# A change to a kernel

A Trainium2 kernel in Tile. Each change is traced through the code before it is run; then its result is given, and at the end why.

## The inputs

From the reference program:

~~~python
D_MODEL = 1024
BATCH = 1
SEQ = 512
DEPTH = 1
HEAD_DIM = 64
N_Q_HEADS = 8
N_KV_HEADS = 2
GQA_GROUP = N_Q_HEADS // N_KV_HEADS
D_ATTN = N_Q_HEADS * HEAD_DIM
D_KV = N_KV_HEADS * HEAD_DIM
N_CONV_GROUPS = 8
D_CONV = D_MODEL - D_ATTN
D_MIX = D_ATTN + D_CONV
D_IN = D_ATTN + 2 * D_KV + 3 * D_CONV
WINDOW = 128
BLOCK = 128
CONV_WIDTH = 3
D_FF = 2816
ROPE_THETA = 10000.0
EPS = 1e-6
N_MOD = 6
DEPTH_2 = 2
N_MIXERS = 2
CHUNK = 64
RMS_EPS = 1e-6
RWKV_HEAD = 64
RWKV_HEADS = D_MODEL // RWKV_HEAD
DECAY_LORA = max(32, int(round(1.8 * D_MODEL ** 0.5 / 32)) * 32)
A_LORA = max(32, int(round(1.8 * D_MODEL ** 0.5 / 32)) * 32)
GATE_LORA = max(32, int(round(0.6 * D_MODEL ** 0.8 / 32)) * 32)
GN_EPS = 64e-5
N_SHIFT_MIX = 6
SGU_BLOCK = 128
D_SGU = D_MODEL
SGU_GROUPS = 8
SGU_GROUP_DIM = D_SGU // SGU_GROUPS
LN_EPS = 1e-5
D_FF_2 = -(-8 * D_MODEL // (3 * 256)) * 256
N_A = (DEPTH_2 + 1) // N_MIXERS + (0 if N_MIXERS == 2 else 0)
N_B = DEPTH_2 // N_MIXERS
def setup_inputs(seed=0):
    out = dict(first_inputs(seed))
    for name, value in second_inputs(seed + 1).items():
        if name != "x":
            out[name + "_2"] = value
    return out
def setup_inputs(seed=0):
    import zlib
    import numpy as np
    out = dict(_drawn_inputs(seed))
    spreads = {}
    factors = {'attn_sinks': 3.502, 'ffn_conv_b': 6.948, 'sgu_b_in_2': 4.075, 'sgu_ln_b_2': 7.987}
    for name, (base, spread) in spreads.items():
        noise = np.random.default_rng([zlib.crc32(name.encode()), seed]).standard_normal(out[name].shape)
        drawn = base * np.exp(spread * noise) if base else spread * noise
        out[name] = __import__('jax').numpy.asarray(drawn.astype(out[name].dtype))
    for name, factor in factors.items():
        out[name] = (out[name] * factor).astype(out[name].dtype)
    return out
~~~

## The kernel

This version passes the check below. Parts that the changes do not touch are left out, as marked.

~~~python
import math
from contextlib import ExitStack
import numpy as np
import concourse.bass as bass
import concourse.tile as tile
from concourse import mybir
F32 = mybir.dt.float32
F32R = mybir.dt.float32r
I32 = mybir.dt.int32
AF = mybir.ActivationFunctionType
ALU = mybir.AluOpType
AX = mybir.AxisListType
P = 128
T = 512
NB = 4
D = 1024
KD = 8
FF = 2816
# ... lines 19 to 29 left out
C_ID = 0
# ... lines 31 to 68 left out
def build(ctx, tc, I, out):
    nc = tc.nc
    V, S, G, TE = nc.vector, nc.scalar, nc.gpsimd, nc.tensor
    cst = ctx.enter_context(tc.tile_pool(name="cst", bufs=1))
    padp = ctx.enter_context(tc.tile_pool(name="padp", bufs=8))
    sml = ctx.enter_context(tc.tile_pool(name="sml", bufs=6))
    pmm = ctx.enter_context(tc.tile_pool(name="pmm", bufs=4, space=bass.MemoryType.PSUM))
# ... lines 76 to 78 left out
    def open_region(name, nbig, raw=4, hl=5):
        x = ExitStack()
        reg["x"] = x
        reg["big"] = x.enter_context(tc.tile_pool(name=f"big{name}", bufs=nbig, reuse_waits="tile"))
        reg["wp"] = x.enter_context(tc.tile_pool(name=f"wp{name}", bufs=hl, reuse_waits="tile"))
# ... lines 84 to 86 left out
    def T2(name, dt=F32, shape=None):
        return reg["big"].tile(shape or [P, T], dt, tag="t", name=name)
    def PM(name, shape=None):
        return pmm.tile(shape or [P, T], F32, tag="mm", name=name)
    def PS(name, shape=None):
        return psm.tile(shape or [P, T], F32, tag="sm", name=name)
    def PQ(name, shape=None):
        return pqm.tile(shape or [P, T], F32, tag="pq", name=name)
    def small(name, n, bufs=None):
        return sml.tile([P, n], F32, tag=f"s{n}", name=name)
    colsf = cst.tile([P, NCOL], F32, name="cols")
    nc.sync.dma_start(out=colsf, in_=I["cols"])
    con = cst.tile([P, C_END], F32, name="con")
    nc.scalar.dma_start(out=con, in_=I["consts"])
    ident = con[:, C_ID : C_ID + P]
    posi = T2("posi", I32)
    nc.scalar.dma_start(out=posi, in_=I["positions"].to_broadcast([P, T]))
    ones = cst.tile([P, P], F32, name="ones")
# ... lines 105 to 115 stand in the diff
        o = COL[name] + i
        return colsf[:, o : o + 1]
    def split(src, name):
        hi = T2(name + "h", F32R)
        lo = T2(name + "l", F32R)
        S.copy(hi, src)
        V.tensor_tensor(out=lo, in0=src, in1=hi, op=ALU.subtract)
        return hi, lo
    def wchunk(W, k0, nk, c0, ncol, name, rows=P):
        raw = reg["wp"].tile([P, nk, ncol], F32, tag="raw", name=name + "r", bufs=reg["raw"])
        w = max(ncol, P)
        hi = reg["wp"].tile([P, nk, w], F32R, tag="hi", name=name + "h")
        lo = reg["wp"].tile([P, nk, w], F32R, tag="lo", name=name + "l")
        if rows == P:
            src = W[k0 * P : (k0 + nk) * P, c0 : c0 + ncol].rearrange("(k p) c -> p k c", p=P)
            nc.sync.dma_start(out=raw, in_=src)
        else:
            nc.sync.dma_start(out=raw[:rows, 0, :], in_=W[k0 : k0 + rows, c0 : c0 + ncol])
        if w > ncol:
            G.memset(hi[:, :, ncol:].bitcast(F32), 0.0)
            G.memset(lo[:, :, ncol:].bitcast(F32), 0.0)
        S.copy(hi[:rows, :, :ncol], raw[:rows])
        V.tensor_tensor(out=lo[:rows, :, :ncol], in0=raw[:rows], in1=hi[:rows, :, :ncol], op=ALU.subtract)
        return hi, lo
    def dense(hs, W, c0, name, ncol=256, k0=0, swap=False):
        nk = len(hs)
        nm = max(1, ncol // P)
        if swap:
            pss = [PM(f"{name}p{m}", [P, 2, 256]) for m in range(2)]
        else:
            pss = [PM(f"{name}p{m}") for m in range(nm)]
        if swap:
            ws = [wchunk(W, k0 + kc, 4, c0, ncol, f"{name}w{kc}") for kc in range(0, nk, 4)]
            for b in range(NB):
                o = pss[b // 2][:, b % 2, :]
                bs = slice(b * P, (b + 1) * P)
                for k in range(nk):
                    hh, hl = hs[k]
                    wh, wl = ws[k // 4]
# ... lines 155 to 158 left out
        for kc in range(0, nk, 4):
            n = min(4, nk - kc)
            wh, wl = wchunk(W, k0 + kc, n, c0, ncol, f"{name}w{kc}")
            for m in range(nm):
                ms = slice(m * P, (m + 1) * P)
                for k in range(n):
                    hh, hl = hs[kc + k]
                    first, last = kc + k == 0, kc + k == nk - 1
# ... lines 167 to 170 left out
    HALF = (slice(0, 256), slice(256, 512))
    def dense_multi(specs, post, name, halves=False, pre=None):
        pss = [[PM(f"{name}{i}p{m}") for m in range(2)] for i in range(len(specs))]
        ws = {}
        nk = len(specs[0][0])
        def block(i, kc, sl):
            hs, W, c0, k0 = specs[i]
            n = min(4, nk - kc)
            if (i, kc) not in ws:
                ws[i, kc] = wchunk(W, (k0 + kc) % (W.shape[0] // P), n, c0, 256, f"{name}w{i}{kc}")
            wh, wl = ws[i, kc]
            for m in range(2):
                ms = slice(m * P, (m + 1) * P)
                o = pss[i][m][:, sl]
                for k in range(n):
                    hh, hl = hs[kc + k]
                    TE.matmul(o, wl[:, k, ms], hh[:, sl], start=kc + k == 0, stop=False)
                    TE.matmul(o, wh[:, k, ms], hl[:, sl], start=False, stop=False)
                    TE.matmul(o, wh[:, k, ms], hh[:, sl], start=False, stop=kc + k == nk - 1)
                if kc + n == nk:
                    post(i, m, pss[i][m], sl)
        if halves:
            for sl in HALF:
                for i in range(len(specs)):
                    for kc in range(0, nk, 4):
                        block(i, kc, sl)
        else:
            for kc in range(0, nk, 4):
                if pre:
# ... lines 200 to 254 stand in the diff
    modT = cst.tile([P, 48], F32, name="modT")
    ada = I["ada_w"]
    def ada_chunk(g, nv=5, merge=True):
        ps = PQ(f"psada{g}", [P, 2])
        raws = []
        for kk in range(4):
            raw = reg["big"].tile([P, 2, 256], F32, tag="ada", name=f"ada{g}_{kk}", bufs=10)
            nc.sync.dma_start(out=raw, in_=ada[kk * 256 : (kk + 1) * 256, g * 256 : (g + 1) * 256].rearrange("(k p) c -> p k c", p=P))
            raws.append(raw)
        va = reg["big"].tile([P, 256], F32, tag="adav", name=f"adav{g}", bufs=2)
        vb = reg["big"].tile([P, 256], F32, tag="adab", name=f"adab{g}", bufs=2)
        for k in range(KD):
            src, ck = raws[k // 2][:, k % 2, :], cact[:, k : k + 1]
            on_v = (k + 1) * nv // KD > k * nv // KD
            if on_v and k == (KD - 1) // nv:
                V.tensor_scalar(out=va, in0=src, scalar1=ck, scalar2=None, op0=ALU.mult)
            elif on_v:
                V.scalar_tensor_tensor(out=va, in0=src, scalar=ck, in1=va, op0=ALU.mult, op1=ALU.add)
            elif k == 0:
                S.activation(out=vb, in_=src, func=AF.Copy, scale=ck)
            else:
                vc = reg["big"].tile([P, 256], F32, tag="adac", name=f"adac{g}{k}", bufs=2)
                S.activation(out=vc, in_=src, func=AF.Copy, scale=ck)
                G.tensor_tensor(out=vb, in0=vb, in1=vc, op=ALU.add)
        if merge:
            V.tensor_tensor(out=va, in0=va, in1=vb, op=ALU.add)
        for q in range(2):
            TE.matmul(ps[:, q : q + 1], va[:, q * P : (q + 1) * P], ones[:, 0:1], start=True, stop=merge)
            if not merge:
                TE.matmul(ps[:, q : q + 1], vb[:, q * P : (q + 1) * P], ones[:, 0:1], start=False, stop=True)
        V.tensor_tensor(out=modT[:, g * 2 : (g + 1) * 2], in0=ps, in1=colsf[:, COL["ada_b"] + 2 * g : COL["ada_b"] + 2 * g + 2], op=ALU.add)
    SH1, SC1, G1, SH2, SC2, G2 = range(6)
    def mod(i, k):
# ... lines 288 to 306 stand in the diff
        ada_chunk(q, 4, False)
        qs = slice(2 * q, 2 * q + 2)
# ... lines 309 to 315 stand in the diff
    G.tensor_tensor(out=ang, in0=ang, in1=con[:, C_INV : C_INV + 1].to_broadcast([P, T]), op=ALU.mult)
    V.tensor_scalar(out=n_, in0=ang, scalar1=1.0 / TWO_PI, scalar2=con[:, C_INV + 2 : C_INV + 3], op0=ALU.mult, op1=ALU.add)
    V.tensor_scalar(out=n_, in0=n_, scalar1=MAGIC, scalar2=-MAGIC, op0=ALU.add, op1=ALU.add)
    src = ang
    for cw in (CW1, CW2, CW3, CW4):
        S.activation(out=u_, in_=n_, func=AF.Copy, scale=cw)
        G.tensor_tensor(out=t_, in0=src, in1=u_, op=ALU.subtract)
        src = t_
    V.tensor_scalar(out=t_, in0=t_, scalar1=con[:, C_INV + 3 : C_INV + 4], scalar2=3.1415925, op0=ALU.add, op1=ALU.min)
    V.tensor_scalar(out=t_, in0=t_, scalar1=-3.1415925, scalar2=None, op0=ALU.max)
    S.activation(out=n_, in_=t_, func=AF.Sin, scale=con[:, C_INV + 1 : C_INV + 2])
# ... lines 327 to 330 left out
    w_in = I["w_in"]
    def rope(ps, bias, name, scale=None):
        xq = T2(name + "x")
        S.activation(out=xq, in_=ps, func=AF.Identity, bias=bias)
# ... lines 335 to 338 left out
        V.tensor_tensor(out=xq, in0=xq, in1=ctab, op=ALU.mult)
        G.tensor_tensor(out=rt, in0=rt, in1=stab, op=ALU.mult)
        V.tensor_tensor(out=xq, in0=xq, in1=rt, op=ALU.add)
# ... lines 342 to 358 left out
        t_ = T2(f"kd{g}")
# ... lines 360 to 362 left out
    ps = PS("vtp", [P, NB, P])
# ... lines 364 to 370 left out
    V.tensor_scalar(out=nsink, in0=sinkb, scalar1=-1.0, scalar2=None, op0=ALU.mult)
    amask = con[:, C_MAT : C_MAT + 256]
    ssa = cst.tile([P, 2, NB], F32, name="ssa")
    yat = [T2(f"yat{n}", shape=[P, 8, 64]) for n in range(NB)]
    def attn_scores(n, g):
        nk = 256 if n else 128
# ... lines 377 to 390 left out
        V.scalar_tensor_tensor(out=nm, in0=mx, scalar=-1.0, in1=nsink[:, 4 * g : 4 * g + 4], op0=ALU.mult, op1=ALU.min)
        es = small(f"es{n}{g}", 4)
        V.tensor_tensor(out=es, in0=sk, in1=nm, op=ALU.add)
# ... lines 394 to 398 left out
        S.activation(out=es, in_=es, func=AF.Exp)
        V.tensor_tensor(out=den, in0=den, in1=es, op=ALU.add)
# ... lines 401 to 416 left out
        V.tensor_tensor(out=y, in0=yp, in1=den.unsqueeze(2).to_broadcast([P, 4, 64]), op=ALU.mult)
        jk = T2("jk", shape=[P, 4, 64])
        S.activation(out=jk, in_=y, func=AF.Square, accum_out=ssa[:, g, n : n + 1])
# ... lines 420 to 428 left out
    def pad_tile(name, npad):
        t_ = padp.tile([P, 516], F32, tag="pad", name=name)
        if npad:
            G.memset(t_[:, 0:npad], 0.0)
        return t_
# ... lines 434 to 441 left out
    for cg in range(2):
        attn_step()
        pss = dense(hs, w_in, 768 + cg * 256, f"gb{cg}")
# ... lines 445 to 450 left out
        pss = dense(hs, w_in, 1792 + cg * 256, f"xs{cg}")
        cv = []
        for m in range(2):
# ... lines 454 to 459 left out
            V.scalar_tensor_tensor(out=t_, in0=pt[:, 0:T], scalar=col("conv_w", j), in1=t_, op0=ALU.mult, op1=ALU.add)
            cv.append(t_)
        attn_step()
        pss = dense(hs, w_in, 1280 + cg * 256, f"gc{cg}")
        for m in range(2):
            j = 2 * cg + m
            V.scalar_tensor_tensor(out=cv[m], in0=pss[m], scalar=col("b_in", 10 + j), in1=cv[m], op0=ALU.add, op1=ALU.mult)
            mmacc(cacc, cv[m], j == 0)
            ycv.append(cv[m])
        for g in range(2):
            ada_chunk(8 + 2 * cg + g)
    attn_step()
    attn_step()
    ysp = [None] * 8
    def mix_norm(kc):
        if kc == 0:
            R = bcast(rstd(cacc, 512, 1e-6, "rc"), "Rc")
            for k in range(4):
# ... lines 478 to 513 stand in the diff
            fs = []
            for f in range(f0, f1, 2):
                gt = []
                def ev(i, m, ps, sl):
                    if sl.stop < T:
                        return
                    if i == 0:
                        gt.append(act(ps, f + m))
                    else:
                        V.tensor_tensor(out=gt[m], in0=ps, in1=gt[m], op=ALU.mult)
                        fs.append(split(gt[m], f"{name}f{f + m}"))
                if f == 0:
                    dense_multi([(hs, Wg, go, 0), (hs, Wu, uo, 0)], ev, f"{name}a", halves=True)
                else:
                    dense_multi([(hs, Wg, go + f * P, 0)], ev, f"{name}g{f}")
# ... lines 529 to 539 stand in the diff
        t_ = T2(f"gt{f}")
        V.tensor_scalar(out=t_, in0=gp[:, 2 : 2 + T], scalar1=col("ffn_conv_w", 44 + f), scalar2=col("ffn_conv_b", f), op0=ALU.mult, op1=ALU.add)
        V.scalar_tensor_tensor(out=t_, in0=gp[:, 1 : 1 + T], scalar=col("ffn_conv_w", 22 + f), in1=t_, op0=ALU.mult, op1=ALU.add)
        V.scalar_tensor_tensor(out=t_, in0=gp[:, 0:T], scalar=col("ffn_conv_w", f), in1=t_, op0=ALU.mult, op1=ALU.add)
        S.activation(out=t_, in_=t_, func=AF.Silu)
        return t_
    def act_silu(ps, f):
# ... lines 547 to 590 stand in the diff
    ydr = nc.dram_tensor("yspill", (KD, P, T), F32).ap()
    gdr = nc.dram_tensor("gspill", (2, P, T), F32).ap()
    BS = 32
    NBK = P // BS
    NP_ = 16 * NBK
    dgt = nc.dram_tensor("dg", (4, NBK, 16, BS, BS), F32).ap()
    dtt = nc.dram_tensor("dt", (4, 2, NBK, 16, BS, BS), F32).ap()
    wr = I["rwkv_w_rkv_2"]
    nka = cst.tile([P, 8], F32, name="nka")
    V.tensor_scalar(out=nka, in0=colsf[:, COL["rwkv_k_a_2"] : COL["rwkv_k_a_2"] + 8], scalar1=-1.0, scalar2=1.0, op0=ALU.mult, op1=ALU.add)
    rks = cst.tile([P, 8, 2], F32, name="rks")
    for a in range(2):
        V.tensor_scalar(out=rks[:, :, a], in0=colsf[:, COL["rwkv_r_k_2"] : COL["rwkv_r_k_2"] + 8], scalar1=con[:, C_SEL + a : C_SEL + a + 1], scalar2=None, op0=ALU.mult)
    mnegs = cst.tile([P, 64], F32, name="mnegs")
    bons = cst.tile([P, 64], F32, name="bons")
    facs = cst.tile([P, 32], F32, name="facs")
# ... lines 607 to 609 left out
    rwa = rwx.enter_context(tc.tile_pool(name="rwa", bufs=1))
    inx = ExitStack()
    mxp = inx.enter_context(tc.tile_pool(name="mxp", bufs=1))
    reg["wp"] = inx.enter_context(tc.tile_pool(name="wpb", bufs=2))
    reg["raw"] = 3
    def R2(pool, tag, name, bufs=1, dt=F32, shape=None):
        return pool.tile(shape or [P, T], dt, tag=tag, name=name, bufs=bufs)
    def split_to(src, hi, lo, eng):
        S.copy(hi, src)
        eng.tensor_tensor(out=lo, in0=src, in1=hi, op=ALU.subtract)
# ... lines 620 to 622 left out
        t_ = R2(mxp, "xx", f"xx{k}", 8)
        G.tensor_tensor(out=t_, in0=hp_[k][:, 0:T], in1=hp_[k][:, 1 : 1 + T], op=ALU.subtract)
# ... lines 625 to 632 left out
    def kr_group(m_, w, g, dst, name):
        pss = dense(m_, w, g * 256, f"{name}{g}")
# ... lines 635 to 641 left out
    def prep(j, pool, sfx):
# ... lines 643 to 663 left out
        S.activation(out=sg[:, :, 1:], in_=v4(pw), func=AF.Sigmoid, bias=col("rwkv_w0_2", j))
        at = R2(rwa, "at", f"at{j}")
        pa = lora(1, ma, f"pa{j}")
        S.activation(out=at, in_=pa, func=AF.Sigmoid, bias=col("rwkv_a0_2", j))
        kk = R2(rwa, "kk", f"kk{j}")
        V.tensor_scalar(out=kk, in0=kj, scalar1=col("rwkv_k_k_2", j), scalar2=None, op0=ALU.mult)
        sq = R2(rwa, "sq", f"sq{j}")
        S.activation(out=sq, in_=kk, func=AF.Square)
# ... lines 672 to 675 left out
        V.tensor_tensor(out=dd, in0=sg, in1=sg[:, :, 64:65].to_broadcast([P, NB, 129]), op=ALU.subtract)
        e1 = pad5(f"e1{j}")
        e2 = pad5(f"e2{j}")
        S.activation(out=e1, in_=dd, func=AF.Exp, scale=-RE)
        S.activation(out=e2, in_=dd, func=AF.Exp, scale=RE)
        k2 = R2(rwa, "k2", f"k2{j}")
        V.tensor_scalar(out=k2, in0=at, scalar1=col("rwkv_k_a_2", j), scalar2=nka[:, j : j + 1], op0=ALU.mult, op1=ALU.add)
        V.tensor_tensor(out=k2, in0=k2, in1=kj, op=ALU.mult)
        V.tensor_tensor(out=at, in0=kk, in1=at, op=ALU.mult)
        rk = R2(rwa, "rk", f"rk{j}")
        V.tensor_tensor(out=rk, in0=rj, in1=k2, op=ALU.mult)
        ps = PQ(f"psn{j}", [P, 2, NB, 2])
# ... lines 688 to 692 left out
        V.tensor_scalar(out=mneg, in0=ps[:, 0].rearrange("p a b -> p (a b)"), scalar1=1e-24, scalar2=-1.0, op0=ALU.max, op1=ALU.mult)
# ... lines 694 to 698 left out
        be = R2(pool, "be" + sfx, f"be{j}", 4 if not sfx else 2, shape=[P, NB, P])
        kh = R2(pool, "kh" + sfx, f"kh{j}", 4 if not sfx else 2, shape=[P, NB, P])
        for hf in range(2):
            hs_ = slice(2 * hf, 2 * hf + 2)
            V.tensor_tensor(out=arl[hf][:, :, 0, :], in0=v4(kk)[:, hs_, :], in1=e1[:, hs_, 0:P], op=ALU.mult)
        V.tensor_tensor(out=be, in0=v4(at), in1=e2[:, :, 1:], op=ALU.mult)
        st.update(ar=arl, be=be, kh=kh, fac=facs[:, 4 * j : 4 * j + 4], mneg=mneg, bon=bon)
        pst[j] = st
        n2 = []
        for a in range(2):
# ... lines 709 to 716 left out
            for n in range(NBK):
                bs = slice(BS * n, BS * n + BS)
# ... lines 719 to 722 left out
        for hf in range(2):
            hs_ = slice(2 * hf, 2 * hf + 2)
            V.tensor_tensor(out=arl[hf][:, :, 1, :], in0=v4(rj)[:, hs_, :], in1=e1[:, hs_, 1:], op=ALU.mult)
        V.tensor_tensor(out=kh, in0=v4(k2), in1=e2[:, :, 1:], op=ALU.mult)
        V.tensor_tensor(out=st["fac"][:, 0:3], in0=e1[:, 0:3, P], in1=e2[:, 1:4, 0], op=ALU.mult)
# ... lines 728 to 755 left out
        lo, hi = slice(0, 64), slice(64, 128)
# ... lines 757 to 791 left out
    def chain(j):
# ... lines 793 to 818 left out
        nxt = score_a(0)
        yield
        for ch in range(NB):
# ... lines 822 to 841 left out
            if ch < NB - 1:
                nxt = score_a(ch + 1)
# ... lines 844 to 875 left out
        V.tensor_scalar(out=va, in0=mv[:, :, 1], scalar1=64e-5, scalar2=None, op0=ALU.add)
        rs = small(f"rs{j}", 8)
        G.tensor_tensor(out=rs, in0=va, in1=mhalf, op=ALU.pow)
        yield
        V.tensor_tensor(out=yv, in0=yv, in1=mv[:, :, 0:1].to_broadcast([P, 8, 64]), op=ALU.subtract)
        V.tensor_tensor(out=yv, in0=yv, in1=rs.unsqueeze(2).to_broadcast([P, 8, 64]), op=ALU.mult)
        G.tensor_tensor(out=Y, in0=Y, in1=gw.unsqueeze(1).to_broadcast([P, NB, P]), op=ALU.mult)
# ... lines 883 to 887 left out
        V.tensor_tensor(out=yv, in0=yv, in1=bv, op=ALU.add)
# ... lines 889 to 892 left out
        S.activation(out=yt_, in_=pt, func=AF.Identity, bias=col("rwkv_gn_b_2", j))
# ... lines 894 to 907 left out
    def mid(c, w, ncol, c0, name, m_):
# ... lines 909 to 911 left out
    t_ = R2(mxp, "ev", "tw", 2)
    S.activation(out=t_, in_=pw, func=AF.Tanh)
# ... lines 914 to 916 left out
    t_ = R2(mxp, "ev", "ta", 2)
# ... lines 918 to 922 left out
    def dense_rest():
# ... lines 924 to 928 left out
        for i_, (c0, nc_) in enumerate(((0, 128), (128, 32))):
# ... lines 930 to 935 left out
        for g in range(4):
            pss = dense(mv_, wr[2], g * 256, f"rv{g}", swap=True)
# ... lines 938 to 952 left out
    rwp = rwpx.enter_context(tc.tile_pool(name="rwp", bufs=2))
# ... lines 954 to 963 left out
    def ahead(b):
        p, sx = (rwp, "B") if b == 2 else (rwa, "")
# ... lines 966 to 979 left out
    for i_ in range(2):
        t_ = T2(f"tg{i_}")
        nc.sync.dma_start(out=t_, in_=gdr[i_])
        mg.append(split(t_, f"mg{i_}"))
    ysp = []
    for j in range(KD):
        g2h, g2l = wchunk(I["rwkv_g2_2"], 0, 1, j * P, P, f"g2_{j}")
        g3h, g3l = wchunk(I["rwkv_g2_2"], 128, 1, j * P, P, f"g3_{j}", rows=32)
        pg = PM(f"pg{j}")
        for i_, (rows, wh, wl, mm) in enumerate(((128, g2h, g2l, mg[0]), (32, g3h, g3l, mg[1]))):
            TE.matmul(pg, wl[:rows, 0, :], mm[0][:rows], start=i_ == 0, stop=False)
            TE.matmul(pg, wh[:rows, 0, :], mm[1][:rows], start=False, stop=False)
            TE.matmul(pg, wh[:rows, 0, :], mm[0][:rows], start=False, stop=i_ == 1)
        yl = T2(f"yl{j}")
# ... lines 994 to 1055 stand in the diff
    wsn = [T2(f"wsn{q}", shape=[P, 4, P]) for q in range(2)]
    for q in range(2):
        nc.scalar.dma_start(out=wsn[q], in_=I["sgu_ws_2"][q * 4 : (q + 1) * 4].rearrange("g i j -> i g j"))
        ps = PS(f"wsp{q}", [P, 4, P])
        for g in range(4):
# ... lines 1061 to 1071 stand in the diff
    bsb = rowb(I["sgu_bs_2"].flatten(), "bsb")
    vv = [[T2(f"sv{b}{q}") for q in range(2)] for b in range(NB)]
    def sgu_v(gs):
        ws = [[wchunk(w_s, kc, 4, 1024 + g * 256, 256, f"sv{g}w{kc}") for kc in (0, 4)] for g in gs]
        pss = [[PM(f"sv{g}p{m}", [P, 2, 256]) for m in range(2)] for g in gs]
        for b in range(NB):
            bs = slice(b * P, (b + 1) * P)
            for i, g in enumerate(gs):
                o = pss[i][b // 2][:, b % 2, :]
                for k in range(KD):
                    hh, hl = hs[k]
                    wh, wl = ws[i][k // 4]
                    TE.matmul(o, hh[:, bs], wl[:, k % 4, :], start=k == 0, stop=False)
                    TE.matmul(o, hl[:, bs], wh[:, k % 4, :], start=False, stop=False)
                    TE.matmul(o, hh[:, bs], wh[:, k % 4, :], start=False, stop=k == KD - 1)
# ... lines 1087 to 1093 left out
    for b in range(NB):
# ... lines 1095 to 1098 left out
        V.bn_aggr(out=mv, in_=st6)
        V.tensor_scalar(out=mv[:, 1:2], in0=mv[:, 1:2], scalar1=1e-5, scalar2=None, op0=ALU.add)
        rs = small(f"lrs{b}", 1)
        G.tensor_tensor(out=rs, in0=mv[:, 1:2], in1=mhalf[:, 0:1], op=ALU.pow)
        for q in range(2):
            V.tensor_scalar(out=vv[b][q], in0=vv[b][q], scalar1=mv[:, 0:1], scalar2=rs, op0=ALU.subtract, op1=ALU.mult)
            V.tensor_tensor(out=vv[b][q], in0=vv[b][q], in1=lnw[q], op=ALU.mult)
            G.tensor_tensor(out=vv[b][q], in0=vv[b][q], in1=lnb[q], op=ALU.add)
    ut = []
    for g in range(4):
        pss = dense(hs, w_s, g * 256, f"su{g}")
        for m in range(2):
            t_ = T2(f"su{2 * g + m}")
            S.activation(out=t_, in_=pss[m], func=AF.Gelu, bias=col("sgu_b_in_2", 2 * g + m))
            ut.append(t_)
    ysp = []
    for g in range(8):
        ps = PS(f"sps{g}", [P, NB, P])
        for b in range(NB):
            TE.matmul(ps[:, b, :], vv[b][g // 4][:, (g % 4) * P : (g % 4 + 1) * P], wst_[g // 4][:, g % 4, :], start=True, stop=True)
        t_ = T2(f"sgt{g}", shape=[P, NB, P])
        V.tensor_tensor(out=t_, in0=ps, in1=bsb[g // 4][:, (g % 4) * P : (g % 4 + 1) * P].unsqueeze(1).to_broadcast([P, NB, P]), op=ALU.add)
        tf = t_.rearrange("p a b -> p (a b)")
# ... lines 1122 to 1131 stand in the diff
]
_KEEP = {"positions", "attn_sinks", "rwkv_gn_w_2"}
def host_arrays(inputs):
    arrays = {}
    for name in _INS:
        a = np.ascontiguousarray(inputs[name])
        if a.dtype.kind in "iu":
            a = a.astype(np.int32)
        if a.ndim > 1 and a.shape[0] == 1 and name not in _KEEP:
# ... lines 1141 to 1147 stand in the diff
def kernel(**inputs):
    import concourse.bacc as _bacc
    from concourse.bass_utils import run_bass_kernel_spmd as _run
# ... lines 1151 to 1159 stand in the diff
~~~

## The check

Each version is built for the chip and then run in the instruction-level simulator with its race detector on. The run must end, and the outputs must be finite and agree with the reference within bounds. A version can fail by a data race, a semaphore race, a deadlock, NaN or inf, wrong values, a read of memory that it has not written, or a refusal by the build. The simulator fills memory that was never written with NaN and refuses most reads of bytes that still belong to an earlier tile. Tile gives a tile its slot at its first write; tiles of one tag take their slots in the order in which the code first writes them, while other ready work may be reordered; a deadlock over slots is found when the kernel is built.

## Change 1, to the kernel above

~~~diff
--- before.py
+++ after.py
@@ -105,11 +105,14 @@
     V.memset(ones, 1.0)
     mhalf = cst.tile([P, 8], F32, name="mhalf")
     V.memset(mhalf, -0.5)
-    xT = []
-    for k in range(KD):
-        t_ = T2(f"x{k}")
-        nc.sync.dma_start(out=t_, in_=I["xt"][k * P : (k + 1) * P, :])
-        xT.append(t_)
+    xk = []
+    for b in range(NB):
+        row = []
+        for c in range(2):
+            t_ = T2(f"x{b}{c}")
+            nc.sync.dma_start(out=t_, in_=I["x"][b * P : (b + 1) * P, c * 512 : (c + 1) * 512])
+            row.append(t_)
+        xk.append(row)
     cact = cst.tile([P, 8], F32, name="cact")
     S.activation(out=cact, in_=colsf[:, COL["c"] : COL["c"] + 8], func=AF.Silu)
     def col(name, i=0):
@@ -200,55 +203,86 @@
                     pre(kc)
                 for i in range(len(specs)):
                     block(i, kc, slice(0, T))
-    class SumSq:
-        def __init__(self, name, n=KD):
-            self.name, self.n, self.acc, self.last = name, n, T2(name + "acc"), None
-        def add(self, k, src, sl):
-            if k == 0:
-                S.activation(out=self.acc[:, sl], in_=src[:, sl], func=AF.Square)
-                return
-            sq = T2("sq")
-            S.activation(out=sq[:, sl], in_=src[:, sl], func=AF.Square)
-            if k < self.n - 1:
-                G.tensor_tensor(out=self.acc[:, sl], in0=self.acc[:, sl], in1=sq[:, sl], op=ALU.add)
-            else:
-                self.last = sq
-        def total(self, sl):
-            w = (sl.stop - sl.start) // P
-            ps = PS(self.name + "s", [P, w])
-            for b in range(w):
-                bs = slice(sl.start + b * P, sl.start + (b + 1) * P)
-                TE.matmul(ps[:, b : b + 1], self.acc[:, bs], ones[:, 0:1], start=True, stop=False)
-                TE.matmul(ps[:, b : b + 1], self.last[:, bs], ones[:, 0:1], start=False, stop=True)
-            return ps
-        def rstd(self, sl, d, eps):
-            w = (sl.stop - sl.start) // P
-            v = small(self.name + "v", w)
-            V.tensor_scalar(out=v, in0=self.total(sl), scalar1=1.0 / d, scalar2=eps, op0=ALU.mult, op1=ALU.add)
-            return rpow(v, self.name + "r", w)
+    def rpow(v, name, n=NB):
+        r = small(name, n)
+        G.tensor_tensor(out=r, in0=v, in1=mhalf[:, :n], op=ALU.pow)
+        return r
+    def mean_pow(s0, s1, d, eps, name, n=1):
+        v = small(name + "v", n)
+        V.tensor_tensor(out=v, in0=s0, in1=s1, op=ALU.add)
+        V.tensor_scalar(out=v, in0=v, scalar1=1.0 / d, scalar2=eps, op0=ALU.mult, op1=ALU.add)
+        return rpow(v, name + "r", n)
+    def square_sum(src, acc):
+        junk = T2("junk")
+        S.activation(out=junk, in_=src, func=AF.Square, accum_out=acc)
+    def diag(r, name):
+        t_ = sml.tile([P, P], F32, tag="diag", name=name, bufs=4)
+        V.tensor_scalar(out=t_, in0=ident, scalar1=r, scalar2=None, op0=ALU.mult)
+        return t_
+    def to_features(src, ds, blocks, evac, name):
+        w = len(blocks) * P
+        sl = slice(blocks[0] * P, blocks[0] * P + w)
+        for kp in range(4):
+            ps = PS(f"{name}{kp}", [P, 2, 256])
+            for j in range(2):
+                k = 2 * kp + j
+                for i, b in enumerate(blocks):
+                    TE.matmul(ps[:, j, i * P : (i + 1) * P], src[b][k // 4][:, (k % 4) * P : (k % 4 + 1) * P], ds[b], start=True, stop=True)
+            for j in range(2):
+                evac(2 * kp + j, ps[:, j, :w], sl)
+    def produce(fs, W, k0, post, name, last=False, pre=None):
+        nk = len(fs)
+        nw = W.shape[0] // P
+        for c in range(2):
+            pss = [PM(f"{name}{c}p{b}") for b in range(NB)]
+            ws = {}
+            for blocks in ((0,), (1,), (2,), (3,)) if last and c else (range(NB),):
+                for kc in range(0, nk, 2):
+                    n = min(2, nk - kc)
+                    if pre and c == 0:
+                        pre(kc)
+                    if kc not in ws:
+                        ws[kc] = wchunk(W, (k0 + kc) % nw, n, c * 512, 512, f"{name}{c}w{kc}")
+                    wh, wl = ws[kc]
+                    for b in blocks:
+                        bs = slice(b * P, (b + 1) * P)
+                        for k in range(n):
+                            hh, hl = fs[kc + k]
+                            f, l = kc + k == 0, kc + k == nk - 1
+                            TE.matmul(pss[b], hh[:, bs], wl[:, k, :], start=f, stop=False)
+                            TE.matmul(pss[b], hl[:, bs], wh[:, k, :], start=False, stop=False)
+                            TE.matmul(pss[b], hh[:, bs], wh[:, k, :], start=False, stop=l)
+                        if kc + n == nk:
+                            post(b, c, pss[b])
     def bcast(r, name, w=NB):
         R = PS(name, [P, w * P])
         for b in range(w):
             TE.matmul(R[:, b * P : (b + 1) * P], r[:, b : b + 1].to_broadcast([P, P]), ident, start=True, stop=True)
         return R
-    def rpow(v, name, n=NB):
-        r = small(name, n)
-        G.tensor_tensor(out=r, in0=v, in1=mhalf[:, :n], op=ALU.pow)
-        return r
-    def mmacc(acc, src, first, sq_eng=None):
+    def mod_row(i, name):
+        o = []
+        for c in range(2):
+            R = bcast(modT[:, i * 8 + c * 4 : i * 8 + c * 4 + 4], f"{name}{c}")
+            t_ = T2(f"{name}row{c}")
+            S.copy(t_, R)
+            o.append(t_)
+        return o
+    def rowb(ap, name):
+        o = [T2(f"{name}{q}") for q in range(2)]
+        for q in range(2):
+            nc.scalar.dma_start(out=o[q], in_=ap[q * 512 : (q + 1) * 512].unsqueeze(0).to_broadcast([P, 512]))
+        return o
+    def mmacc(acc, src, first):
         if first:
             S.activation(out=acc, in_=src, func=AF.Square)
         else:
             sq = T2("sq")
             S.activation(out=sq, in_=src, func=AF.Square)
             G.tensor_tensor(out=acc, in0=acc, in1=sq, op=ALU.add)
-    def colsum(acc, name):
-        ps = PS(name, [P, NB])
+    def rstd(acc, d, eps, name):
+        ps = PS(name + "s", [P, NB])
         for b in range(NB):
             TE.matmul(ps[:, b : b + 1], acc[:, b * P : (b + 1) * P], ones[:, 0:1], start=True, stop=True)
-        return ps
-    def rstd(acc, d, eps, name):
-        ps = colsum(acc, name + "s")
         v = small(name + "v", NB)
         V.tensor_scalar(out=v, in0=ps, scalar1=1.0 / d, scalar2=eps, op0=ALU.mult, op1=ALU.add)
         return rpow(v, name + "r")
@@ -288,19 +322,25 @@
         return modT[:, i * 8 + k : i * 8 + k + 1]
     gs1 = cst.tile([P, 8], F32, name="gs1")
     gs2 = cst.tile([P, 8], F32, name="gs2")
-    sacc = T2("sacc")
+    ss = small("ss", 8)
+    for b in range(NB):
+        for c in range(2):
+            square_sum(xk[b][c], ss[:, c * 4 + b : c * 4 + b + 1])
+    r = mean_pow(ss[:, 0:4], ss[:, 4:8], D, 1e-6, "x", NB)
+    ds = [diag(r[:, b : b + 1], f"xd{b}") for b in range(NB)]
+    xn = []
     for k in range(KD):
-        t_ = T2(f"xsq{k}") if k else sacc
-        S.activation(out=t_, in_=xT[k], func=AF.Square)
-        if k:
-            V.tensor_tensor(out=sacc, in0=sacc, in1=t_, op=ALU.add)
-    R = bcast(rstd(sacc, D, 1e-6, "xr"), "R1")
-    def affine_split(src, R, s, sh, hi, lo, sl, name):
-        t_ = T2(name)
-        V.scalar_tensor_tensor(out=t_[:, sl], in0=src[:, sl], scalar=s, in1=R, op0=ALU.mult, op1=ALU.mult)
-        S.activation(out=hi[:, sl], in_=t_[:, sl], func=AF.Identity, bias=sh)
-        V.scalar_tensor_tensor(out=lo[:, sl], in0=t_[:, sl], scalar=sh, in1=hi[:, sl], op0=ALU.add, op1=ALU.subtract)
-    ALL = slice(0, T)
+        ps = PS(f"xtp{k}")
+        for b in range(NB):
+            TE.matmul(ps[:, b * P : (b + 1) * P], xk[b][k // 4][:, (k % 4) * P : (k % 4 + 1) * P], ds[b], start=True, stop=True)
+        t_ = T2(f"xn{k}")
+        S.copy(t_, ps)
+        xn.append(t_)
+    def affine_split(src, s, sh, hi, lo, eng, name):
+        t_ = T2(name)[:, : src.shape[-1]]
+        S.activation(out=hi, in_=src, func=AF.Identity, scale=s, bias=sh)
+        V.tensor_scalar(out=t_, in0=src, scalar1=s, scalar2=sh, op0=ALU.mult, op1=ALU.add)
+        eng.tensor_tensor(out=lo, in0=t_, in1=hi, op=ALU.subtract)
     hs = []
     for q in range(4):
         ada_chunk(4 + q, 4, False)
@@ -309,7 +349,7 @@
         V.scalar_tensor_tensor(out=gs1[:, qs], in0=modT[:, 8 + 2 * q : 10 + 2 * q], scalar=1.0, in1=colsf[:, COL["norm1_g"] + 2 * q : COL["norm1_g"] + 2 * q + 2], op0=ALU.add, op1=ALU.mult)
         for k in range(2 * q, 2 * q + 2):
             hi, lo = T2(f"h1_{k}h", F32R), T2(f"h1_{k}l", F32R)
-            affine_split(xT[k], R, gs1[:, k : k + 1], mod(SH1, k), hi, lo, ALL, f"h1_{k}t")
+            affine_split(xn[k], gs1[:, k : k + 1], mod(SH1, k), hi, lo, G if k % 2 else V, f"h1_{k}t")
             hs.append((hi, lo))
     ang, n_, t_, u_ = [reg["big"].tile([P, T], F32, tag="rope", name=f"rope{i}", bufs=4) for i in range(4)]
     G.tensor_copy(ang, posi)
@@ -478,36 +518,38 @@
                 V.scalar_tensor_tensor(out=ycv[k], in0=ycv[k], scalar=col("out_norm_conv_g", k), in1=R, op0=ALU.mult, op1=ALU.mult)
                 ysp[k] = split(ycv[k], f"yc{k}")
             return
-        sa = small("sa", NB)
-        V.tensor_tensor(out=sa, in0=ssa[:, 0, :], in1=ssa[:, 1, :], op=ALU.add)
-        V.tensor_scalar(out=sa, in0=sa, scalar1=1.0 / 512, scalar2=1e-6, op0=ALU.mult, op1=ALU.add)
-        ra = rpow(sa, "ra")
-        for b in range(NB):
-            V.tensor_scalar(out=yat[b], in0=yat[b], scalar1=ra[:, b : b + 1], scalar2=None, op0=ALU.mult)
+        ra = mean_pow(ssa[:, 0, :], ssa[:, 1, :], 512, 1e-6, "ra", NB)
+        ds = [diag(ra[:, b : b + 1], f"rad{b}") for b in range(NB)]
         for k in range(4):
             ps = PS(f"yatp{k}")
             for b in range(NB):
-                TE.transpose(ps[:, b * P : (b + 1) * P], yat[b].rearrange("p a c -> p (a c)")[:, k * P : (k + 1) * P], ident)
-            t_ = T2(f"yan{k}")
-            V.tensor_scalar(out=t_, in0=ps, scalar1=col("out_norm_attn_g", k), scalar2=None, op0=ALU.mult)
-            ysp[4 + k] = split(t_, f"ya{k}")
-    sum2 = SumSq("n2")
-    def wo_post(k, ps, sl):
-        V.scalar_tensor_tensor(out=xT[k][:, sl], in0=ps[:, sl], scalar=mod(G1, k), in1=xT[k][:, sl], op0=ALU.mult, op1=ALU.add)
-        sum2.add(k, xT[k], sl)
-    dense_multi([(ysp, I["w_o"], g * 256, 4) for g in range(2)], lambda i, m, ps, sl: wo_post(2 * i + m, ps, sl), "wo", pre=mix_norm)
+                TE.matmul(ps[:, b * P : (b + 1) * P], yat[b].rearrange("p a c -> p (a c)")[:, k * P : (k + 1) * P], ds[b], start=True, stop=True)
+            hi, lo = T2(f"ya{k}h", F32R), T2(f"ya{k}l", F32R)
+            g_ = col("out_norm_attn_g", k)
+            S.activation(out=hi, in_=ps, func=AF.Copy, scale=g_)
+            V.scalar_tensor_tensor(out=lo, in0=ps, scalar=g_, in1=hi, op0=ALU.mult, op1=ALU.subtract)
+            ysp[4 + k] = (hi, lo)
+    def two_sums(name):
+        t_ = cst.tile([P, NB, 2], F32, name=name)
+        return t_
+    g1row = mod_row(G1, "g1")
     for g in range(12, 20):
         ada_chunk(g)
     V.scalar_tensor_tensor(out=gs2, in0=modT[:, 32:40], scalar=1.0, in1=colsf[:, COL["norm2_g"] : COL["norm2_g"] + 8], op0=ALU.add, op1=ALU.mult)
     hs = [(T2(f"h2_{k}h", F32R), T2(f"h2_{k}l", F32R)) for k in range(KD)]
-    def wo_half(i, m, ps, sl):
-        k = 4 + 2 * i + m
-        wo_post(k, ps, sl)
-        if k == KD - 1:
-            R = bcast(sum2.rstd(sl, D, 1e-6), "R2", 2)
-            for k in range(KD):
-                affine_split(xT[k], R, gs2[:, k : k + 1], mod(SH2, k), *hs[k], sl, f"h2_{k}t")
-    dense_multi([(ysp, I["w_o"], g * 256, 4) for g in (2, 3)], wo_half, "wp", halves=True)
+    sx1 = two_sums("sx1")
+    ds1 = {}
+    def wo_post(b, c, ps):
+        t_ = T2("wot")
+        V.tensor_tensor(out=t_, in0=ps, in1=g1row[c], op=ALU.mult)
+        (V if c else G).tensor_tensor(out=xk[b][c], in0=xk[b][c], in1=t_, op=ALU.add)
+        square_sum(xk[b][c], sx1[:, b, c : c + 1])
+        if c == 0:
+            return
+        ds1[b] = diag(mean_pow(sx1[:, b, 0:1], sx1[:, b, 1:2], D, 1e-6, f"n2{b}"), f"n2d{b}")
+        if b % 2:
+            to_features(xk, ds1, (b - 1, b), lambda k, ps, sl: affine_split(ps, gs2[:, k : k + 1], mod(SH2, k), hs[k][0][:, sl], hs[k][1][:, sl], G if k % 2 else V, f"h2_{k}t"), f"n2t{b}")
+    produce(ysp, I["w_o"], 4, wo_post, "wo", last=True, pre=lambda kc: mix_norm(kc) if kc in (0, 4) else None)
     FSPLIT = [(0, 8), (8, 16), (16, 22)]
     def ffn(hs, Wg, go, Wu, uo, Wd, act, post, name, mid=None):
         for hf, (f0, f1) in enumerate(FSPLIT):
@@ -529,11 +571,7 @@
                     dense_multi([(hs, Wu, uo + f * P, 0)], lambda i, m, ps, sl: ev(1, m, ps, sl), f"{name}u{f}")
                 if mid:
                     mid(f)
-            last = hf == len(FSPLIT) - 1
-            for g in range(2 if last else 4):
-                dense_multi([(fs, Wd, g * 256, f0)], lambda i, m, ps, sl: post(hf, 2 * g + m, ps, sl), f"{name}d{hf}{g}")
-            if last:
-                dense_multi([(fs, Wd, g * 256, f0) for g in (2, 3)], lambda i, m, ps, sl: post(hf, 4 + 2 * i + m, ps, sl), f"{name}e", halves=True)
+            produce(fs, Wd, f0, lambda b, c, ps: post(hf, b, c, ps), f"{name}d{hf}", last=hf == len(FSPLIT) - 1)
     def act_conv(ps, f):
         gp = pad_tile(f"gp{f}", 2)
         S.copy(gp[:, 2 : 2 + T], ps)
@@ -547,44 +585,54 @@
         t_ = T2(f"gs{f}")
         S.activation(out=t_, in_=ps, func=AF.Silu)
         return t_
-    sumf, sumg = SumSq("nf"), SumSq("ng")
     ng = lambda i, j, k: col("norm_gains_2", (i * 4 + j) * 8 + k)
-    xdr = nc.dram_tensor("xspill", (KD, P, T), F32).ap()
+    xdr = nc.dram_tensor("xspill", (NB, 2, P, 512), F32).ap()
     hp_ = []
     fgg = cst.tile([P, 8], F32, name="fgg")
     V.tensor_tensor(out=fgg, in0=colsf[:, COL["final_norm_g"] : COL["final_norm_g"] + 8], in1=colsf[:, COL["norm_gains_2"] : COL["norm_gains_2"] + 8], op=ALU.mult)
-    rfs = []
-    def post1(hf, k, ps, sl):
-        V.scalar_tensor_tensor(out=xT[k][:, sl], in0=ps[:, sl], scalar=mod(G2, k), in1=xT[k][:, sl], op0=ALU.mult, op1=ALU.add)
+    fgrow = rowb(I["final_norm_g"], "fg")
+    sxf, sxg = two_sums("sxf"), two_sums("sxg")
+    dsf = {}
+    g2row = []
+    def mid1(f):
+        if f < 8:
+            ada_chunk(20 + f // 2)
+        if f == 6:
+            g2row.extend(mod_row(G2, "g2"))
+    def hp_evac(k, ps, sl):
+        if sl.start == 0:
+            hp_.append(pad_tile(f"hp{k}", 1))
+        S.activation(out=hp_[k][:, 1 + sl.start : 1 + sl.stop], in_=ps, func=AF.Copy, scale=fgg[:, k : k + 1])
+    def post1(hf, b, c, ps):
+        t_ = T2("wdt")
+        x = xk[b][c]
+        last = hf == 2 and c
+        V.tensor_tensor(out=t_, in0=ps, in1=g2row[c], op=ALU.mult)
+        (V if last else G).tensor_tensor(out=x, in0=x, in1=t_, op=ALU.add)
         if hf < 2:
             return
-        sumf.add(k, xT[k], sl)
+        square_sum(x, sxf[:, b, c : c + 1])
         t_ = T2("xg")
-        V.tensor_scalar(out=t_[:, sl], in0=xT[k][:, sl], scalar1=col("final_norm_g", k), scalar2=None, op0=ALU.mult)
-        sumg.add(k, t_, sl)
-        if k < KD - 1:
+        (V if last else G).tensor_tensor(out=t_, in0=x, in1=fgrow[c], op=ALU.mult)
+        square_sum(t_, sxg[:, b, c : c + 1])
+        if c == 0:
             return
-        rf = sumf.rstd(sl, D, 1e-6)
-        rfs.append(rf)
-        v = small("rhv", 2)
-        V.tensor_tensor(out=v, in0=sumg.total(sl), in1=rf, op=ALU.mult)
-        V.tensor_tensor(out=v, in0=v, in1=rf, op=ALU.mult)
+        rf = mean_pow(sxf[:, b, 0:1], sxf[:, b, 1:2], D, 1e-6, f"rf{b}")
+        v = small("rhv", 1)
+        V.tensor_tensor(out=v, in0=sxg[:, b, 0:1], in1=sxg[:, b, 1:2], op=ALU.add)
+        for _ in range(2):
+            V.tensor_tensor(out=v, in0=v, in1=rf, op=ALU.mult)
         V.tensor_scalar(out=v, in0=v, scalar1=1.0 / D, scalar2=1e-6, op0=ALU.mult, op1=ALU.add)
-        rh = rpow(v, "rh", 2)
-        rr = small("rfh", 2)
-        G.tensor_tensor(out=rr, in0=rf, in1=rh, op=ALU.mult)
-        R = bcast(rr, "Rfh", 2)
-        for k in range(KD):
-            if sl.start == 0:
-                hp_.append(pad_tile(f"hp{k}", 1))
-            V.scalar_tensor_tensor(out=hp_[k][:, 1 + sl.start : 1 + sl.stop], in0=xT[k][:, sl], scalar=fgg[:, k : k + 1], in1=R, op0=ALU.mult, op1=ALU.mult)
-    ffn(hs, I["w_up"], 0, I["w_up"], FF, I["w_down"], act_conv, post1, "f1", mid=lambda f: ada_chunk(20 + f // 2) if f < 8 else None)
-    for i_, sl in enumerate(HALF):
-        Rf = bcast(rfs[i_], f"Rf{i_}", 2)
-        for k in range(KD):
-            V.scalar_tensor_tensor(out=xT[k][:, sl], in0=xT[k][:, sl], scalar=col("final_norm_g", k), in1=Rf, op0=ALU.mult, op1=ALU.mult)
-    for k in range(KD):
-        nc.scalar.dma_start(out=xdr[k], in_=xT[k])
+        rh = rpow(v, f"rh{b}", 1)
+        V.tensor_tensor(out=rh, in0=rh, in1=rf, op=ALU.mult)
+        dsf[b] = diag(rh, f"rhd{b}")
+        if b % 2:
+            to_features(xk, dsf, (b - 1, b), hp_evac, f"hpt{b}")
+        for q in range(2):
+            t_ = T2(f"x2{b}{q}")
+            V.scalar_tensor_tensor(out=t_, in0=xk[b][q], scalar=rf, in1=fgrow[q], op0=ALU.mult, op1=ALU.mult)
+            nc.scalar.dma_start(out=xdr[b, q], in_=t_)
+    ffn(hs, I["w_up"], 0, I["w_up"], FF, I["w_down"], act_conv, post1, "f1", mid=mid1)
     kdr = nc.dram_tensor("kspill", (KD, P, T), F32).ap()
     rdr = nc.dram_tensor("rspill", (KD, P, T), F32).ap()
     vdr = nc.dram_tensor("vspill", (P, NB, D), F32).ap()
@@ -994,62 +1042,63 @@
         nc.sync.dma_start(out=yl, in_=ydr[j])
         V.tensor_tensor(out=yl, in0=pg, in1=yl, op=ALU.mult)
         ysp.append(split(yl, f"yg{j}"))
-    xT = []
-    for k in range(KD):
-        t_ = T2(f"xb{k}")
-        nc.scalar.dma_start(out=t_, in_=xdr[k])
-        xT.append(t_)
+    xk = []
+    for b in range(NB):
+        row = []
+        for c in range(2):
+            t_ = T2(f"xb{b}{c}")
+            nc.scalar.dma_start(out=t_, in_=xdr[b, c])
+            row.append(t_)
+        xk.append(row)
     class Resid:
         def __init__(self, i, nj, nxt, name):
-            self.i, self.nj, self.nxt, self.name = i, nj, nxt, name
-            self.hh = [None] * KD
-            self.sumh = SumSq(name + "h")
-            self.sumx = SumSq(name + "x") if nxt else None
-            self.hs = None
-        def put(self, k, ps, sl, add=False, sq=True):
-            if self.hh[k] is None:
-                self.hh[k] = T2(f"{self.name}h{k}")
-            h = self.hh[k]
-            if add:
-                V.tensor_tensor(out=h[:, sl], in0=ps[:, sl], in1=h[:, sl], op=ALU.add)
+            self.nxt, self.name = nxt, name
+            self.hh = [[T2(f"{name}h{b}{c}") for c in range(2)] for b in range(NB)]
+            self.row = rowb(I["norm_gains_2"][i, nj], name + "g")
+            self.sh, self.sx = two_sums(name + "sh"), two_sums(name + "sx")
+            self.ds = {}
+            if nxt:
+                self.hs = [(T2(f"{name}n{k}h", F32R), T2(f"{name}n{k}l", F32R)) for k in range(KD)]
+        def put(self, b, c, ps, first=True, last=True):
+            h = self.hh[b][c]
+            if first and not last:
+                S.copy(h, ps)
+                return
+            if first:
+                src = ps
             else:
-                S.copy(h[:, sl], ps[:, sl])
-            if sq:
-                self.sumh.add(k, h, sl)
-                if k == KD - 1:
-                    self.finish(sl)
-        def finish(self, sl):
-            name = self.name
-            R = bcast(self.sumh.rstd(sl, D, 1e-6), name + "R", (sl.stop - sl.start) // P)
-            for k in range(KD):
-                h = self.hh[k]
-                V.scalar_tensor_tensor(out=h[:, sl], in0=h[:, sl], scalar=ng(self.i, self.nj, k), in1=R, op0=ALU.mult, op1=ALU.mult)
-                (G if k % 3 == 1 else V).tensor_tensor(out=xT[k][:, sl], in0=xT[k][:, sl], in1=h[:, sl], op=ALU.add)
+                V.tensor_tensor(out=h, in0=ps, in1=h, op=ALU.add)
+                src = h
+            if last:
+                square_sum(src, self.sh[:, b, c : c + 1])
+                (V if c or first else G).tensor_tensor(out=h, in0=src, in1=self.row[c], op=ALU.mult)
+                if c:
+                    self.finish(b)
+        def evac(self, k, ps, sl):
+            hi, lo = self.hs[k]
+            g_ = ng(*self.nxt, k)
+            S.activation(out=hi[:, sl], in_=ps, func=AF.Copy, scale=g_)
+            V.scalar_tensor_tensor(out=lo[:, sl], in0=ps, scalar=g_, in1=hi[:, sl], op0=ALU.mult, op1=ALU.subtract)
+        def finish(self, b):
+            r = mean_pow(self.sh[:, b, 0:1], self.sh[:, b, 1:2], D, 1e-6, f"{self.name}r{b}")
+            for c in range(2):
+                x = xk[b][c]
+                V.scalar_tensor_tensor(out=x, in0=self.hh[b][c], scalar=r, in1=x, op0=ALU.mult, op1=ALU.add)
                 if self.nxt:
-                    self.sumx.add(k, xT[k], sl)
+                    square_sum(x, self.sx[:, b, c : c + 1])
                 else:
-                    nc.sync.dma_start(out=out[k * P : (k + 1) * P, sl], in_=xT[k][:, sl])
-            if not self.nxt:
-                return
-            if self.hs is None:
-                self.hs = [(T2(f"{name}n{k}h", F32R), T2(f"{name}n{k}l", F32R)) for k in range(KD)]
-            R = bcast(self.sumx.rstd(sl, D, 1e-6), name + "Q", (sl.stop - sl.start) // P)
-            for k in range(KD):
-                t_ = T2(f"{name}t{k}")
-                hi, lo = self.hs[k]
-                V.scalar_tensor_tensor(out=t_[:, sl], in0=xT[k][:, sl], scalar=ng(*self.nxt, k), in1=R, op0=ALU.mult, op1=ALU.mult)
-                S.copy(hi[:, sl], t_[:, sl])
-                (G if k % 2 else V).tensor_tensor(out=lo[:, sl], in0=t_[:, sl], in1=hi[:, sl], op=ALU.subtract)
-    def proj_out(ysp, W, name, res):
-        dense_multi([(ysp, W, g * 256, 0) for g in range(2)], lambda i, m, ps, sl: res.put(2 * i + m, ps, sl), name + "a")
-        dense_multi([(ysp, W, g * 256, 0) for g in (2, 3)], lambda i, m, ps, sl: res.put(4 + 2 * i + m, ps, sl), name + "b", halves=True)
+                    nc.sync.dma_start(out=out[b * P : (b + 1) * P, c * 512 : (c + 1) * 512], in_=x)
+            if self.nxt:
+                self.ds[b] = diag(mean_pow(self.sx[:, b, 0:1], self.sx[:, b, 1:2], D, 1e-6, f"{self.name}q{b}"), f"{self.name}d{b}")
+                if b % 2:
+                    to_features(xk, self.ds, (b - 1, b), self.evac, f"{self.name}t{b}")
     def ffn_block(hs, i, name, nxt):
         res = Resid(i, 3, nxt, name)
         ffn(hs, I["ffn_w_gate_2"][i], 0, I["ffn_w_up_2"][i], 0, I["ffn_w_down_2"][i], act_silu,
-            lambda hf, k, ps, sl: res.put(k, ps, sl, hf > 0, hf == 2), name)
-        return res.hs
+            lambda hf, b, c, ps: res.put(b, c, ps, hf == 0, hf == 2), name)
+        return res.hs if nxt else None
     res = Resid(0, 1, (0, 2), "ro")
-    proj_out(ysp, I["rwkv_w_o_2"], "rp", res)
+    produce(ysp, I["rwkv_w_o_2"], 0, res.put, "rp", last=True)
     hs = ffn_block(res.hs, 0, "fa", (1, 0))
     w_s = I["sgu_w_in_2"]
     wst_ = [T2(f"wst{q}", shape=[P, 4, P]) for q in range(2)]
@@ -1061,11 +1110,6 @@
             TE.transpose(ps[:, g, :], wsn[q][:, g, :], ident)
         S.copy(wst_[q], ps)
         G.memset(wst_[q][64:128, :, 0:64], 0.0)
-    def rowb(ap, name):
-        o = [T2(f"{name}{q}") for q in range(2)]
-        for q in range(2):
-            nc.scalar.dma_start(out=o[q], in_=ap[q * 512 : (q + 1) * 512].unsqueeze(0).to_broadcast([P, 512]))
-        return o
     bvb = rowb(I["sgu_b_in_2"].flatten()[1024:2048], "bvb")
     lnw = rowb(I["sgu_ln_w_2"].flatten(), "lnw")
     lnb = rowb(I["sgu_ln_b_2"].flatten(), "lnb")
@@ -1122,10 +1166,10 @@
         V.tensor_tensor(out=tf, in0=tf, in1=ut[g], op=ALU.mult)
         ysp.append(split(tf, f"sgs{g}"))
     res = Resid(1, 1, (1, 2), "so")
-    proj_out(ysp, I["sgu_w_out_2"], "sp", res)
+    produce(ysp, I["sgu_w_out_2"], 0, res.put, "sp", last=True)
     ffn_block(res.hs, 1, "fb", None)
 _INS = [
-    "positions", "ada_w", "w_in", "attn_sinks", "w_o", "w_up", "w_down", "rwkv_w_rkv_2",
+    "x", "positions", "final_norm_g", "norm_gains_2", "ada_w", "w_in", "attn_sinks", "w_o", "w_up", "w_down", "rwkv_w_rkv_2",
     "rwkv_w1_2", "rwkv_w2_2", "rwkv_a1_2", "rwkv_a2_2", "rwkv_g1_2", "rwkv_g2_2", "rwkv_gn_w_2",
     "rwkv_w_o_2", "sgu_w_in_2", "sgu_b_in_2", "sgu_ln_w_2", "sgu_ln_b_2", "sgu_ws_2", "sgu_bs_2",
     "sgu_w_out_2", "ffn_w_gate_2", "ffn_w_up_2", "ffn_w_down_2",
@@ -1141,7 +1185,6 @@
             a = a[0]
         arrays[name] = np.ascontiguousarray(a)
     arrays["consts"] = make_consts()
-    arrays["xt"] = np.ascontiguousarray(np.asarray(inputs["x"])[0].T)
     rows = np.concatenate([np.asarray(inputs[n]).reshape(k, P) for n, k in ROWS])
     arrays["cols"] = np.ascontiguousarray(rows.T)
     return arrays
@@ -1151,9 +1194,9 @@
     arrays = host_arrays(inputs)
     nc = _bacc.Bacc("TRN2", target_bir_lowering=False, num_devices=1)
     aps = {n: nc.dram_tensor(f"in_{n}", a.shape, mybir.dt.from_np(a.dtype), kind="ExternalInput").ap() for n, a in arrays.items()}
-    out = nc.dram_tensor("out_0", (D, T), F32, kind="ExternalOutput").ap()
+    out = nc.dram_tensor("out_0", (T, D), F32, kind="ExternalOutput").ap()
     with tile.TileContext(nc, schedule_with_timeline_sim=True) as tc:
         with ExitStack() as ctx:
             build(ctx, tc, aps, out)
     r = _run(nc, [{f"in_{n}": a for n, a in arrays.items()}], core_ids=[0])
-    return np.ascontiguousarray(r.results[0]["out_0"].T).reshape(1, T, D)
+    return r.results[0]["out_0"].reshape(1, T, D)
~~~

### Trace

1. Hunks in order.
 - Input: `xT` (8 feature-major tiles) becomes `xk[b][c]`, 8 token-major tiles [P,512], tag "t".
 - Helpers: `SumSq` and `colsum` go. `mean_pow`, `square_sum`, `diag` (tag "diag", bufs=4), `to_features`, `produce`, `mod_row` and `rowb` come in; `mmacc` loses an argument.
 - First norm: `ss`, four diagonals, `xn`, a new `affine_split`.
 - Mixer norm, `w_o`, FFN tail, `post1`, and `xdr` with shape (NB,2,P,512).
 - `Resid` becomes token-major; `proj_out` is replaced by `produce`.
 - `_INS` gains three names; `xt` goes; the output is (T,D).

2. Input shapes. `x` is (1,512,1024); `host_arrays` tests `a.shape[0] == 1` and `name not in _KEEP`, takes `a[0]` (within the excerpt), giving (512,1024). Slice b=0,c=0 is rows 0:128, columns 0:512; b=3,c=1 is rows 384:512, columns 512:1024. `norm_gains_2[i, nj]` must give 1024 values; the old `(i * 4 + j) * 8 + k` fits an array of [2,4,1024]. The output slices fit (512,1024), and the host reshapes without a transpose.

3. First norm. `ss[:, c * 4 + b]` gets all eight columns from `accum_out`: b=0,c=0 writes 0; b=3,c=1 writes 7. `mean_pow(ss[:, 0:4], ss[:, 4:8], D, ...)` then adds the two halves of each token. All columns are written before the read. Does the diagonal matmul transpose correctly? The Trainium skill states a matmul as lhsT.T @ rhs, so out[feature, token] = sum over k of x[k, feature]·diag[k, token] = x[token, feature]·r[token]. That is the normalised transpose. Four 128-column groups with `start=True, stop=True` fill one bank; each is a single matmul, so the clearing of the bank's bits by the next start loses no partial sum.

4. `affine_split`. At the first use `src` is `xn[k]` in SBUF; in `wo_post` it is `ps[:, j, :w]`, PSUM [P,256]. Can G touch PSUM here? GpSimd has no path to PSUM. `S.activation` and `V.tensor_scalar` read `src`; `eng.tensor_tensor` reads only `t_` and `hi`, both SBUF. That closes. The value is s·x+sh, and lo is the remainder from the same hi.

5. `produce`, shapes. lhsT is `hh[:, bs]` [128,128], rhs `wh[:, k, :]` [128,512], output [128 tokens, 512], which is 2 KiB, one bank. Four `pss` tiles match `bufs=4`. c=0: kc=0,2,4,6 over b=0..3; start only at block 0, stop only at the third product of the last block. No second group opens in the same tile. c=1 first writes `pss[0]` after `post(0,0)` releases its slot; post needs nothing from c=1, so no cycle arises.

6. `produce`, weight slots. A chunk [P,2,512] has the bytes of the old [P,4,256]. With `last and c`, blocks are (0,), (1,), (2,), (3,), so all chunks stay live: nk=8 gives 4; nk=6 gives 3. The default `hl=5` holds 4. If a later region uses another count, its line is left out; the old halves form with two specs of nk=8 also held 2·2=4 chunks.

7. Row order for `w_o`: k0=4, nw=8, so kc=0→4, 2→6, 4→0, 6→2. `ysp[0:4]` is the convolution, `ysp[4:8]` the attention, matching the old modulo. `pre` runs at kc 0 and 4 in c=0 only, before `fs[kc + k]` is unpacked, so no `None` is read. For `w_down`, f0=0,8,16 with n up to 22 blocks fits.

8. Modulation rows. `bcast` gives R[p,n]=modT[n,b]; `mod_row` takes columns i·8+c·4 to +4. G1 needs columns 16..23, chunks 8..11, emitted in the convolution loop before. G2 needs 40..47, chunks 20..23; `mid1` emits 20 at f=0 and 23 at f=6, then fills `g2row`. The first `post1` comes after f=6. No unwritten read.

9. `wo_post` and `post1`. `V` takes the PSUM product into `wot` or `wdt`; G or V then adds SBUF operands. `ds1[0]` and `ds1[1]` exist when b=1 calls `to_features(xk, ds1, (0,1))`; b=3 uses 2 and 3. c=0 of every b precedes c=1, so both columns of `sx1[:, b]` and both halves of `xk[b]` are final. In `post1`, rh comes from sum((x·fg)²)·rf²/D+eps, the diagonal is rh·rf, and `fgg` supplies the two gains: the old formula. `hp_` is appended at sl.start=0 for k=0..7, and filled 1:257, then 257:513; `pad_tile(.., 1)` sets column 0.

10. Small slots. `post1` makes per b: mean_pow v, rf, rhv, rh, four s1 tiles of six. rf's last reader, the `x2` product, comes before the next b's tiles in the code. "diag" holds four; each set has its readers before the fifth is first written. No cycle there.

11. `two_sums`. `t_ = cst.tile([P, NB, 2], F32, name=name)` has no tag, and `cst` has bufs=1. Would `sxf` and `sxg` share one slot? If the tag came from the variable `t_`, the interleaved `sxf` and `sxg` writes would deadlock. An explicit `name=` is passed, distinct for every call; the inferred variable name serves where none is given. The printed code has no untagged tile in a reused variable to settle this, so a risk stays.

12. Slots of tag "t", whose count is left out. Around `w_o`: before, 8 xT + 16 ysp + 16 hs + accumulator + temporary = 42; now 8+16+16+2 `g1row`+1 = 43. In the first FFN, after f=6: 8 xk + 16 hs + 16 fs + 2 fgrow + 2 g2row + 1 wdt = 45, against about 41 before. The attention stage holds 24 for x and hs, plus q, k, v, yat, ycv and gate tiles, so it plausibly needs as many, but its lines are partly omitted.
 Late region: before, 16+8+8+16 plus about five SumSq tiles and temporaries; now 16+8+8+16+2+1 = 51. FFN there: about 51. No growth.

13. `Resid`. With defaults, `src = ps`; `V if c or first` picks V, so G never sees PSUM. For the FFN: hf=0 copies, hf=1 adds, hf=2 adds, squares, and scales; G is used only with `src = h`. `finish(b)` runs at c=1 with both halves ready and computes x + hh·r. `evac` has one PSUM input and SBUF `hi`. `xk` is rebound before the first `Resid`, and the closure sees the reloaded tiles; `xdr[b, q]` is written and read with the same index. With `nxt` None, `sx` and `hs` are not read.

14. Removed names. `SumSq`, `xT`, `colsum`, `R1` and `ALL` have no printed reader left; `HALF`, `rstd`, `bcast` and `mmacc` remain. `rowb` now stands ahead of every use.

15. Weighing. No operand, index or order fault follows from the printed lines. The riskiest new access is the interleaved use of `sxf` and `sxg` in `cst`, closed as far as visible by the distinct `name=name`; next is the 45-tile peak in the first FFN against an unseen count. Both would be deadlocks. The forecast is a pass.

Verdict before the run: it passes the check (chance of passing: 77 in 100).

### Result

The version passed the check.

## Why change 1 passed

A near version deadlocked:

~~~text
DeadlockException: Deadlock detected!
Tile gp0_2630 (needed by I-2631, InstMemset from kernel.py::472) is waiting for a slot of tag 'pad' of pool 'padp' (bufs=8); all of that tag's slots are held by hp0_2446, hp1_2448, hp2_2450, hp3_2452, hp4_2454, hp5_2456, hp6_2458, hp7_2460.
Tile f1g20p0_2743 (needed by I-2751, InstMatmult from kernel.py::190) is waiting for a slot of tag 'mm' of pool 'pmm' (bufs=4); all of that tag's slots are held by f1a0p0_2470, f1a0p1_2471, f1a1p0_2472, f1a1p1_2473.
[cut]
~~~

From that version to this one:

~~~diff
--- before.py
+++ after.py
@@ -588,5 +588,5 @@
     ng = lambda i, j, k: col("norm_gains_2", (i * 4 + j) * 8 + k)
     xdr = nc.dram_tensor("xspill", (NB, 2, P, 512), F32).ap()
-    hp_ = [pad_tile(f"hp{k}", 1) for k in range(KD)]
+    hp_ = []
     fgg = cst.tile([P, 8], F32, name="fgg")
     V.tensor_tensor(out=fgg, in0=colsf[:, COL["final_norm_g"] : COL["final_norm_g"] + 8], in1=colsf[:, COL["norm_gains_2"] : COL["norm_gains_2"] + 8], op=ALU.mult)
@@ -600,4 +600,8 @@
         if f == 6:
             g2row.extend(mod_row(G2, "g2"))
+    def hp_evac(k, ps, sl):
+        if sl.start == 0:
+            hp_.append(pad_tile(f"hp{k}", 1))
+        S.activation(out=hp_[k][:, 1 + sl.start : 1 + sl.stop], in_=ps, func=AF.Copy, scale=fgg[:, k : k + 1])
     def post1(hf, b, c, ps):
         t_ = T2("wdt")
@@ -624,5 +628,5 @@
         dsf[b] = diag(rh, f"rhd{b}")
         if b % 2:
-            to_features(xk, dsf, (b - 1, b), lambda k, ps, sl: S.activation(out=hp_[k][:, 1 + sl.start : 1 + sl.stop], in_=ps, func=AF.Copy, scale=fgg[:, k : k + 1]), f"hpt{b}")
+            to_features(xk, dsf, (b - 1, b), hp_evac, f"hpt{b}")
         for q in range(2):
             t_ = T2(f"x2{b}{q}")
~~~

The place that could most easily have broken is the pool `padp`, with `bufs=8` and one tag "pad". The FFN's gate tiles, `gp = pad_tile(f"gp{f}", 2)`, and the eight `hp{k}` tiles share those slots. A tile takes its slot at its first write, and `pad_tile` writes at once: `G.memset(t_[:, 0:npad], 0.0)`.

The near version built `hp_ = [pad_tile(f"hp{k}", 1) for k in range(KD)]` before the FFN was emitted. The message shows the result: `gp0` waits for a slot of tag 'pad' while hp0 to hp7 hold all eight. The hp tiles are filled only in `post1` at `hf == 2`, which depends on the gate tiles, so they cannot be released first. The `f1g20p0` wait on `mm`, held by the four `f1a` tiles, is likely a consequence.

In this version `hp_evac` runs `hp_.append(pad_tile(f"hp{k}", 1))` under `if sl.start == 0`, inside the b=1 call of `to_features` in the last `produce`. All 22 gp tiles are first written before that, and nothing on their way to release needs an hp tile. The rule, a slot at first write and in code order within a tag, comes from Tile's stated behaviour and the message.

On a chip. No chip run of this version is shown, and a pass in the simulator leaves that open.

The trace in hindsight. The pass was reached without weighing the deciding pool: step 9 describes when `hp_` is appended and filled, but never sets `bufs=8` against the gp tiles.

Step 10 holds: per b, `mean_pow` makes two s1 tiles (its v and rf), `rhv` is one and `rpow` makes rh, four of six, and the `x2` products that read rf stand before the next b's tiles in the code.

Steps 6 and 12 rested on left-out lines. Step 11's guess about `cst` tags is settled by the build, as are the tag "t" doubts of step 12.

To carry over. When tiles that live past a phase share a tag with that phase's temporaries, find the first write of each, a padding memset included, and count the slots held when the temporaries need theirs.
